# A change to a kernel

A Trainium2 kernel in raw Bass. Each change is traced through the code before it is run; then its result is given, and at the end why.

## The inputs

From the reference program:

~~~python
D_MODEL = 2048
BATCH = 1
SEQ = 256
DEPTH = 1
D_MIX = D_MODEL
D_LRU = D_MIX // 2
D_RWKV = D_MIX - D_LRU
LRU_HEADS = 8
LRU_HEAD_DIM = D_LRU // LRU_HEADS
CONV_WIDTH = 4
LRU_C = 8.0
RWKV_HEAD_DIM = 64
RWKV_HEADS = D_RWKV // RWKV_HEAD_DIM
DECAY_LORA = 64
AAA_LORA = 64
GATE_LORA = 160
RWKV_COLS = 3 * D_RWKV + DECAY_LORA + AAA_LORA + GATE_LORA
IN_COLS = 2 * D_LRU + RWKV_COLS
PEER_HEADS = 8
PEER_NKEYS = 128
PEER_EXPERTS = PEER_NKEYS * PEER_NKEYS
PEER_DQ = 256
PEER_DHALF = PEER_DQ // 2
PEER_TOPK = 16
PEER_BLOCK = 128
NORM_EPS = 1e-6
GN_EPS = 64e-5
kernel_name = "hybrid_rglru_rwkv7_peer"
~~~

The reference program's inputs, by name, type and shape:

~~~text
x: float32 [1, 256, 2048]
norm1_g: float32 [1, 2048]
w_in: float32 [1, 2048, 5408]
conv_w: float32 [1, 4, 1024]
conv_b: float32 [1, 1024]
lru_wa: float32 [1, 8, 128, 128]
lru_ba: float32 [1, 1024]
lru_wi: float32 [1, 8, 128, 128]
lru_bi: float32 [1, 1024]
lru_lambda: float32 [1, 1024]
rwkv_mu: float32 [1, 3360]
rwkv_w0: float32 [1, 1024]
rwkv_w2: float32 [1, 64, 1024]
rwkv_a0: float32 [1, 1024]
rwkv_a2: float32 [1, 64, 1024]
rwkv_g2: float32 [1, 160, 1024]
rwkv_k_k: float32 [1, 1024]
rwkv_k_a: float32 [1, 1024]
rwkv_r_k: float32 [1, 16, 64]
rwkv_lnx_w: float32 [1, 1024]
rwkv_lnx_b: float32 [1, 1024]
w_out: float32 [1, 2048, 2048]
norm2_g: float32 [1, 2048]
peer_wq: float32 [1, 2048, 2048]
peer_keys: float32 [1, 8, 2, 128, 128]
peer_u: float32 [1, 16384, 2048]
peer_v: float32 [1, 16384, 2048]
normf_g: float32 [2048]
~~~

## The kernel

This version passes the check below. Parts that the changes do not touch are left out, as marked.

~~~python
from contextlib import ExitStack
import numpy as np
import concourse.bass as bass
from concourse import mybir
F32 = mybir.dt.float32
F32R = mybir.dt.float32r
U32 = mybir.dt.uint32
BF16 = mybir.dt.bfloat16
ALU = mybir.AluOpType
ACT = mybir.ActivationFunctionType
AX_X = mybir.AxisListType.X
P = 128
SEQ = 256
# ... lines 14 to 16 left out
PIECE = 1024
# ... lines 18 to 22 left out
NKEY = 128
HEADS = 8
TOPK = 16
NR = 5
# ... lines 27 to 49 left out
N_Q = KC
N_U = NKEY
N_V = NKEY
N_QUAD = NKEY // 4
T_OUT = N_IN
T_Q = T_OUT + N_OUT
T_U = T_Q + N_Q
T_V = T_U + N_U
N_MASK = 10
TOPK_TILE = 96
ROOM = [{0, 1, 2, 3, 4, 6, 7, 8, 9}] * 3 + [{2, 3, 4, 6, 7, 8, 9}]
SUM_ORDER = [(t, 2 * half + j) for half in range(2) for t in range(NT2) for j in range(2)]
U_EXP = 50
U_FIRST = 65
DD = 1472
DS = D - DD
# ... lines 66 to 79 stand in the diff
MU = {t: {"r": 0, "k": CT, "v": 2 * CT, "lora": 3 * CT}[ORDER[t][0]] + ORDER[t][1] for t in SHIFTED}
MARKS = [range(9, 18), range(18, 27), range(27, 36), range(36, N_IN)]
RWKV_JOBS = ["zw", "za", "gate", "ss", "kb", "bsum", "vt", "bt", "kt",
             "m1_0", "m1_1", "m3_0", "m3_1", "m2_0", "m2_1"]
for _lv in range(1, 6):
    RWKV_JOBS += [f"y{_lv}_0", f"y{_lv}_1"]
    for _half in range(2):
# ... lines 87 to 89 left out
def psum_plan():
# ... lines 91 to 112 left out
    for t in range(N_U):
        names.append(("tile", T_U + t, t % NR))
    for i in range(3):
        names.append(("idx", i, NR + i))
    names += [("peer", i, i) for i in range(8)]
    uses, plan = [0] * 8, {}
    for name, i, bank in names:
# ... lines 120 to 122 left out
PLAN = psum_plan()
def full_counts():
    counts, out = [0] * 8, {}
    for (name, i), (bank, _) in PLAN.items():
# ... lines 127 to 131 left out
def hybrid_layer_kernel(nc, a, out):
    ctx = ExitStack()
    with ctx:
        sems = {}
        def sem(name):
            if name not in sems:
                sems[name] = ctx.enter_context(nc.semaphore(name))
            return sems[name]
        base = [16512]
        def at(name, shape, dt, offset):
            return nc.alloc_sbuf_tensor_at(name, shape, dt, offset=offset)
        def place(name, shape, dt=F32):
            size = 4 * int(np.prod(shape[1:]))
            t = at(name, shape, dt, base[0])
            base[0] += (size + 31) // 32 * 32
            return t
        raw_at = base[0]
        raw = [place(f"raw{i}", [P, PIECE]) for i in range(NR)]
        lo = [at(f"lo{i}", [P, PIECE], F32R, raw_at + 4 * PIECE * i) for i in range(NR)]
        hi = [place(f"hi{i}", [P, PIECE], F32R) for i in range(NR)]
# ... lines 152 to 161 left out
        xpad = at("xpad", [P, SEQ + 3], F32, idx_at + 1024)
        diag = [at(f"diag{i}", [P, P], F32, idx_at + o) for i, o in enumerate((448, 2080))]
# ... lines 164 to 168 left out
        identb = at("identb", [P, P], BF16, end)
        assert end + 256 <= nc.sbuf_usable_end, (end, nc.sbuf_usable_end)
        def ar(name, first, shape, dt=F32):
            assert first + int(np.prod(shape[1:])) * (2 if dt == BF16 else 4) // 4 <= ARENA_F, name
            return at(name, shape, dt, ARENA + 4 * first)
        Zq = ar("Zq", 0, [P, N_QUAD, SEQ, 4])
# ... lines 175 to 256 left out
        jrow = ar("jrow", TK + 3584, [P, NT2, PICKS], BF16)
        rowf = ar("rowf", TK + 3712, [P, NT2, PICKS])
        row_ids = at("row_ids", [P, NT2, PICKS], U32, mshift_at)
        wgt = at("wgt", [P, SEQ], F32, mshift_at + 1024)
        vraw = [at(f"vraw{i}", [P, DD], F32, raw_at + 4 * DD * i) for i in range(V_RAWS)]
        vlo = [at(f"vlo{i}", [P, DD], F32R, raw_at + 4 * DD * i) for i in range(V_RAWS)]
# ... lines 263 to 274 stand in the diff
                    raw_at + 4096 * (NR + slots[i // 2]) + 2048 * (i % 2)) for i in range(N_CAST)]
        a_hi = [at(f"a_hi{i}", [P, 4, SEQ], F32R, raw_at + 43008 + 4096 * i) for i in range(2)]
        a_lo = [at(f"a_lo{i}", [P, 4, SEQ], F32R, raw_at + 51200 + 4096 * i) for i in range(2)]
        got = [at(f"got{i}", [P, DS], F32, raw_at + 59392 + 4 * DS * ((i + 3) % N_GATHER))
               for i in range(N_GATHER)]
        wT = at("wT", [P, NT2, PICKS], F32, raw_at + 4 * DD * V_RAWS)
        assert 4 * DD * V_RAWS + 1024 <= 24576 and 24576 + 4 * DD * V_HIS <= 43008
        assert 59392 + 4 * DS * 3 >= 65536 + 768 and 59392 + 4 * DS * N_GATHER <= 73728
        madeJ = [ar(f"madeJ{i}", 30720 + 512 * i, [P, TOK4, P]) for i in range(3)]
        madeI = [ar(f"madeI{i}", 32256 + 256 * i, [P, TOK4, P], BF16) for i in range(2)]
# ... lines 285 to 289 left out
        ps = ctx.enter_context(nc.psum_tensor("ps", [P, 8, 512], F32))
        jrow_dram = nc.dram_tensor("jrow_spill", (SEQ, PICKS), BF16, kind="Internal").ap()
        x2_dram = nc.dram_tensor("x2_spill", (P, NT2 * D), F32, kind="Internal").ap()
        oneJ_dram = nc.dram_tensor("oneJ_spill", (N_TOK4, P, TOK4 * P), F32, kind="Internal").ap()
        oneI_dram = nc.dram_tensor("oneI_spill", (N_TOK4, P, TOK4 * P), BF16, kind="Internal").ap()
        def pick_bank(g):
            return ps[:, (0, 1, 5)[g % 3]]
        def gate_bank(g):
            return ps[:, 2 + g % 3]
# ... lines 299 to 305 stand in the diff
            else:
                k = g % N_ONEI
                eng.wait_ge(sem(f"oneI_in{k}"), 16 * (g // N_ONEI + (1 if k >= N_FIRST else 0)))
        def wait_jcast(eng, g):
            c = g * TOK4 // BC_TOK
            eng.wait_ge(sem(f"jcast_in{c % N_CAST}"), 16 * (c // N_CAST + 1))
        def cast_tokens(g):
            return jcast[g * TOK4 // BC_TOK % N_CAST][:, TOK4 * g % BC_TOK:TOK4 * g % BC_TOK + TOK4]
# ... lines 314 to 316 left out
        free = [sem(f"bank_free{i}") for i in range(8)]
        raw_in = [sem(f"raw_in{i}") for i in range(NR)]
        hi_done, lo_done, mm_done = sem("hi_done"), sem("lo_done"), sem("mm_done")
# ... lines 320 to 331 left out
        def bank(name, i):
            return ps[:, PLAN[name, i][0]]
        def freed(name, i):
            return free[PLAN[name, i][0]]
        def wait_full(eng, name, i):
            b, n = PLAN[name, i]
            if name == "tile":
                eng.wait_ge(mm_done, 2 * i + 2)
            else:
                eng.wait_ge(full[b], FULLS[name, i])
        def wait_free(eng, name, i):
            b, n = PLAN[name, i]
            if n:
                eng.wait_ge(free[b], n)
        def wait_read(eng, name, i):
            b, n = PLAN[name, i]
            eng.wait_ge(free[b], n + 1)
        def wait_raw(eng, n, it=0, step=2 * NR):
            eng.wait_ge(raw_in[n % NR], it * (16 * step // NR) + 16 * (n // NR + 1))
        def wait_slot(eng, n, it=0, step=2 * NR):
            eng.wait_ge(mm_done, it * step + (n - NR + 1))
# ... lines 353 to 358 left out
        def _(sync):
            xv = a["x"].rearrange("o (t p) d -> p (o t) d", p=P)
            for t in range(NT2):
                for q in range(2):
                    part = slice(PIECE * q, PIECE * q + PIECE)
                    sync.dma_start(x_sb[:, t, part], xv[:, t, part]).then_inc(sem(f"x_in{t}_{q}"), 16)
# ... lines 365 to 367 left out
            def load(n, src):
                if n >= NR:
                    sync.wait_ge(mm_done, n - NR + 1)
                sync.dma_start(raw[n % NR][:, :], src).then_inc(raw_in[n % NR], 16)
# ... lines 372 to 381 left out
            for t in range(N_U):
                for half in range(2):
                    load(2 * (T_U + t) + half, a["peer_u"][t, half])
            def load_v(k):
                i, half = k // 2, k % 2
                cols_v = slice(PIECE * half, PIECE * half + N_V_COLS[half])
                sync.wait_ge(mm_done, 2 * T_V + max(k - 2 * V_RAWS + 1, 0))
                sync.dma_start(vraw[i % V_RAWS][:, cols_v], a["peer_v"][i, :, cols_v]).then_inc(
                    sem(f"v_in{k % (2 * V_RAWS)}"), 16)
            def load_one_i(g):
                if g < N_FIRST:
# ... lines 393 to 395 left out
                if g >= N_FIRST + N_ONEI:
                    sync.wait_ge(sem("oneG_made"), g - N_ONEI + 1)
                sync.dma_start(oneI[g % N_ONEI][:, :, :].rearrange("p t i -> p (t i)"),
                               oneI_dram[g]).then_inc(sem(f"oneI_in{g % N_ONEI}"), 16)
            def load_one_j(g):
                if g >= N_ONEJ:
                    sync.wait_ge(sem("gates_made"), g - N_ONEJ + 1)
                sync.dma_start(oneJ[g % N_ONEJ][:, :, :].rearrange("p t j -> p (t j)"),
                               oneJ_dram[g]).then_inc(sem(f"oneJ_in{g % N_ONEJ}"), 16)
            for i in range(3):
                sync.wait_ge(sem(f"oneJ_out{i}"), 16 * ((N_TOK4 - i + 2) // 3))
            for i in range(2):
                sync.wait_ge(sem(f"oneI_out{i}"), 16 * (N_TOK4 // 2))
            sync.wait_ge(mm_done, 2 * T_V - 4)
            for g in range(N_FIRST):
                load_one_i(g)
            sync.wait_ge(mm_done, 2 * T_V)
            for s in range(N_TOK4 + S_LAG - 3):
                if s == 0:
                    load_one_i(N_FIRST)
                    load_one_i(N_FIRST + 1)
                if S_LAG - 3 <= s < N_TOK4 + S_LAG - 3:
                    load_one_j(s - S_LAG + 3)
                if N_FIRST + 2 <= s + 2 < N_TOK4:
# ... lines 420 to 439 left out
        def _(pool):
            pool.wait_ge(mm_done, 2)
# ... lines 442 to 446 left out
            pool.wait_ge(mm_done, 6)
            pool.dma_start(blk, a["consts"][:, 2 * P:3 * P]).then_inc(sem("blk_in"), 16)
            for q in range(2):
                rows = slice(CHUNK * q, CHUNK * q + CHUNK)
# ... lines 451 to 454 left out
            pool.wait_ge(mm_done, 12)
# ... lines 456 to 472 left out
            for g in range(N_TOK4):
# ... lines 474 to 479 left out
            def cast_rows(c):
                if c < N_CAST:
                    pool.wait_ge(mm_done, 2 * T_V - 4 + c // 2)
                else:
                    for q in range(2):
                        pool.wait_ge(sem(f"oneJT_made{q}"), c - N_CAST + 1)
                pool.dma_start(jcast[c % N_CAST][:, :, :].rearrange("p t e -> p (t e)"),
                               jrow_dram[c * BC_TOK:(c + 1) * BC_TOK].rearrange(
# ... lines 488 to 499 stand in the diff
            def gather(k):
# ... lines 501 to 508 stand in the diff
                    out=got[k % N_GATHER][:, :], out_offset=None, in_=v_rows,
                    in_offset=bass.IndirectOffsetOnAxis(ap=row_ids[:, t, e:e + 1], axis=0),
                    element_offset=DD).then_inc(
                    sem(f"got_in{k % N_GATHER}"), 16)
            pool.wait_ge(sem("jrow_out"), 32)
# ... lines 514 to 524 stand in the diff
                    q = (k - 128) // 8
                    pool.wait_ge(sem("alo_done"), 6 + q // 2)
                    t, part = q // 4, slice(q % 4 * (DD // 4), (q % 4 + 1) * (DD // 4))
                    pool.dma_start(xr[:, t, part], x2_dram[:, t * D:(t + 1) * D][:, part]).then_inc(
                        sem("rows_in"), 16)
                if k >= 192 and k % 8 == 0 and k < 224:
                    q = (k - 192) // 8
# ... lines 532 to 536 left out
        def _(act):
# ... lines 538 to 540 left out
            def hi_piece(n, it=0, step=2 * NR):
                wait_raw(act, n, it, step)
                if n >= NR:
                    wait_slot(act, n, it, step)
                nc.scalar.activation(hi[n % NR][:, :], raw[n % NR][:, :], ACT.Copy).then_inc(hi_done, 1)
# ... lines 546 to 549 left out
            def squares(x, sq_out, cuts, wait_sum):
                for q, (t, j) in enumerate(SUM_ORDER):
# ... lines 552 to 577 left out
            def result(t):
# ... lines 579 to 581 left out
                if kind == "xb":
                    if c:
                        act.wait_ge(sem("conv_done"), c)
                    nc.scalar.activation(xpad[:, 3:3 + SEQ], pb, ACT.Copy).then_inc(freed("tile", t), 1)
                elif kind == "gate":
                    nc.scalar.activation(gate[:, c], pb, ACT.Gelu_apprx_tanh).then_inc(
                        freed("tile", t), 1)
# ... lines 589 to 612 left out
            for g in range(GROUPS):
# ... lines 614 to 625 left out
                ins.then_inc(freed("zw", g), 1)
# ... lines 627 to 630 left out
                ins.then_inc(freed("za", g), 1)
                wait_full(act, "gate", g)
                nc.scalar.activation(gT[:, :, :].rearrange("p c t -> p (c t)"), bank("gate", g),
                                     ACT.Copy).then_inc(freed("gate", g), 1)
# ... lines 635 to 643 left out
                nc.scalar.activation(kn[:, :], bank("ss", g)[:, 0:8], ACT.Sqrt).then_inc(
                    freed("ss", g), 1)
                m(2)
                m(3)
                for name, dst in (("vt", Vt), ("bt", Bt), ("kt", Kt)):
                    wait_full(act, name, g)
                    nc.scalar.activation(dst[:, :, :, :].rearrange("p c k t -> p (c k t)"),
                                         bank(name, g), ACT.Copy).then_inc(freed(name, g), 1)
                m(4)
                for lv in range(1, 6):
                    for half in range(2):
                        for name, dst in (("t", Tm), ("tt", TT)):
                            job = f"{name}{lv}_{half}"
                            if (job, g) not in PLAN:
                                continue
                            wait_full(act, job, g)
                            nc.scalar.activation(
                                dst[:, 4 * half:4 * half + 4].rearrange("p a b -> p (a b)"),
                                bank(job, g)[:, 0:4 * CHUNK], ACT.Copy).then_inc(freed(job, g), 1)
                for c in range(4):
                    rows = slice(64 * (c % 2), 64 * (c % 2) + 64)
                    wait_full(act, f"r{c}", g)
                    nc.scalar.activation(Rm[rows, :, :].rearrange("p a b -> p (a b)"),
                                         bank(f"r{c}", g)[rows, 0:256], ACT.Copy).then_inc(
                        freed(f"r{c}", g), 1)
# ... lines 669 to 684 left out
            for c in range(CT):
# ... lines 686 to 688 left out
                nc.scalar.activation(li[:, c], bank("lru", c)[:, SEQ:2 * SEQ], ACT.Tanh, scale=0.5,
                                     bias=hbi[:, c:c + 1]).then_inc(freed("lru", c), 1)
# ... lines 691 to 712 left out
            def scores_out(t):
                wait_full(act, "sub", t)
                nc.scalar.activation(sub[:, :, t, :], bank("sub", t)[:, 0:2 * P].rearrange(
                    "p (a b) -> p a b", a=2), ACT.Copy).then_inc(freed("sub", t), 1)
            for t in range(N_Q):
                hi_piece(2 * (T_Q + t) + 2)
                hi_piece(2 * (T_Q + t) + 3)
                if t >= 2:
                    scores_out(t - 2)
                wait_full(act, "tile", T_Q + t)
                nc.scalar.activation(qT[t % 2][:, :], bank("tile", T_Q + t)[:, 0:SEQ], ACT.Copy).then_inc(
                    freed("tile", T_Q + t), 1)
# ... lines 725 to 733 stand in the diff
                    hi_piece(2 * (T_U + i) + 2)
                    hi_piece(2 * (T_U + i) + 3)
                if i == 4 * 30:
                    for q in range(3):
                        act.wait_ge(sem(f"oneJ_out{q}"), 16 * ((N_TOK4 - q + 2) // 3))
                    for q in range(2):
                        act.wait_ge(sem(f"oneI_out{q}"), 16 * (N_TOK4 // 2))
# ... lines 741 to 743 left out
                if i:
                    scores_in(i - 1)
# ... lines 746 to 749 left out
                if i == U_FIRST:
                    for q in range(3):
                        wait_full(act, "idx", q)
                        nc.scalar.activation(idxT[:, q], bank("idx", q)[:, 0:SEQ], ACT.Copy).then_inc(
                            freed("idx", q), 1)
            def v_hi(k):
                i, half = k // 2, k % 2
                cols_v = slice(PIECE * half, PIECE * half + N_V_COLS[half])
                act.wait_ge(sem(f"v_in{k % (2 * V_RAWS)}"), 16 * (k // (2 * V_RAWS) + 1))
                act.wait_ge(mm_done, 2 * T_V + max(k - 2 * V_HIS + 1, 0))
                nc.scalar.activation(vhi[i % V_HIS][:, cols_v], vraw[i % V_RAWS][:, cols_v],
# ... lines 761 to 768 stand in the diff
                    sem("far_made"), 1)
                act.wait_ge(sem("far_made"), g // 2 + 1)
                nc.scalar.activation(one_jt(g)[:, :, :], one_jt(g)[:, :, :], ACT.Relu, scale=-1.0,
                                     bias=one_c).then_inc(sem("oneJT_made1"), 1)
            def gates_in(g):
                act.wait_ge(sem("gates_made"), g + 1)
                nc.scalar.activation(
                    Zq[:, :, TOK4 * g:TOK4 * g + TOK4, :].rearrange(
                        "p q t k -> p q (t k)").rearrange("p q (k t) -> p q k t", k=4),
                    gate_bank(g).rearrange("p (t q k) -> p q k t", t=TOK4, k=4), ACT.Copy).then_inc(
                    sem("gates_placed"), 1)
            def weights_turned(t):
                act.wait_ge(sem("wT_out"), t + 1)
                nc.scalar.activation(wT[:, t], sum_bank(t)[:, 0:P], ACT.Copy).then_inc(
# ... lines 783 to 796 stand in the diff
                if s in (54, 58):
                    v_hi((s - 54) // 4)
                if s == 64:
                    act.wait_ge(sem("oneJT_made0"), N_TOK4 // 2)
                if 64 <= s < 68:
                    v_hi(s - 62)
            def act_hi(q, part=slice(0, 4)):
                if q >= 2:
                    act.wait_ge(mm_done, 2 * T_V + 8 * (q - 1))
                nc.scalar.activation(
                    a_hi[q % 2][:, part, :].rearrange("p k (g t) -> p k g t", t=TOK4),
                    Zq[:, q].rearrange("p t k -> p (t k)").rearrange(
                        "p (g k t) -> p k g t", k=4, t=TOK4)[:, part], ACT.Copy).then_inc(
                    sem("ahi_done"), 1)
            act.wait_ge(sem("gates_made"), N_TOK4)
            act.wait_ge(sem("gates_placed"), N_TOK4)
            for k in range(4):
                act_hi(0, slice(k, k + 1))
# ... lines 815 to 840 left out
            for j in range(2):
                part = slice(512 * j, 512 * j + 512)
                ins = nc.scalar.activation(xg[:, part], xg[:, part], ACT.Copy, scale=rs[:, 1:2])
            ins.then_inc(sem("xg_done"), 1)
        @block.vector
        def _(dve):
# ... lines 847 to 855 left out
            def out_of(ins, name, i):
                ins.then_inc(freed(name, i), 1)
                wait_read(dve, name, i)
            def lo_piece(n, it=0, step=2 * NR):
                dve.wait_ge(hi_done, it * step + (n + 1))
                V.tensor_tensor(lo[n % NR][:, :], raw[n % NR][:, :], hi[n % NR][:, :].bitcast(F32),
# ... lines 862 to 873 left out
            def sum_squares(i):
                dve.wait_ge(sem("squares_done"), 8 * i)
                V.tensor_reduce(ssq, ssq8.rearrange("p (t j) -> p t j", t=NT2), AX_X,
                                ALU.add).then_inc(sem("ssq_done"), 1)
            def turned_lo(job, gain):
                for j in range(8):
# ... lines 880 to 884 left out
                    ins.then_inc(freed(job, j), 1)
# ... lines 886 to 890 left out
            for t in range(NT2):
                dve.wait_ge(sem(f"x_in{t}_0"), 16)
                link(V.tensor_tensor_reduce(
                    out=x_sq[:, t, 0:PIECE], in0=x_sb[:, t, 0:PIECE], in1=x_sb[:, t, 0:PIECE], scale=1.0,
                    scalar=0.0, op0=ALU.mult, op1=ALU.add, accum_out=ssq8[:, 2 * t:2 * t + 1]))
                dve.wait_ge(sem("x_squared"), t + 1)
                V.tensor_tensor(ssq[:, t:t + 1], ssq8[:, 2 * t:2 * t + 1], ssq8[:, 2 * t + 1:2 * t + 2],
                                ALU.add).then_inc(sem("row_sum"), 1)
# ... lines 899 to 910 left out
            ts(omu, colr("mu"), -1.0, 1.0, ALU.mult, ALU.add)
            link(ts(oka, colr("k_a"), -1.0, 1.0, ALU.mult, ALU.add))
            V.tensor_copy(identb[:, :], ident[:, :])
            for q in range(2):
                rows = slice(CHUNK * q, CHUNK * q + CHUNK)
# ... lines 916 to 918 left out
            def result(t):
                kind, c = ORDER[t]
                if kind == "xb":
                    wait_read(dve, "tile", t)
                    link(ts(xc[:, c], xpad[:, 3:3 + SEQ], col("conv_w", 3 * CT + c), col("conv_b", c),
                            ALU.mult, ALU.add))
                    link(stt(xc[:, c], xpad[:, 2:2 + SEQ], col("conv_w", 2 * CT + c), xc[:, c],
                             ALU.mult, ALU.add))
                    link(stt(xc[:, c], xpad[:, 1:1 + SEQ], col("conv_w", CT + c), xc[:, c],
                             ALU.mult, ALU.add))
# ... lines 929 to 969 left out
            for g in range(GROUPS):
# ... lines 971 to 995 left out
                for c in range(2):
                    link(ts(k2[:, c], aT[:, c], cg("k_a", c), oka[:, 2 * g + c:2 * g + c + 1],
                            ALU.mult, ALU.add))
# ... lines 999 to 1028 left out
                for par in range(2):
                    mine = slice(4 * par, 4 * par + 4)
# ... lines 1031 to 1038 left out
                    V.tensor_tensor(Tm[:, mine, :], Tm[:, mine, :], mask_b(idc[:, :], 4), ALU.add)
                    mark(V.tensor_tensor(TT[:, mine, :], TT[:, mine, :], mask_b(idc[:, :], 4), ALU.add),
# ... lines 1041 to 1053 left out
                for c in range(4):
                    rows = slice(64 * (c % 2), 64 * (c % 2) + 64)
# ... lines 1056 to 1069 left out
                    if c % 2:
# ... lines 1071 to 1074 left out
                        link(V.tensor_reduce(gsum[:, t], yp, AX_X, ALU.add))
                        out_of(stt(yd, gsum[:, t].unsqueeze(2).broadcast_to([P, 4, 64]), -1.0 / 64, yp,
                                   ALU.mult, ALU.add), f"yc{t}", g)
                        link(V.tensor_tensor(ysq[:, :, :], yd, yd, ALU.mult))
                        mark(V.tensor_reduce(gvar[:, t], ysq[:, :, :], AX_X, ALU.add),
# ... lines 1080 to 1086 left out
                for c in range(2):
                    ins = ts(yT[:, c], bank("yt", g)[:, c * SEQ:(c + 1) * SEQ], cg("lnw", c),
                             cg("lnb", c), ALU.mult, ALU.add)
                out_of(ins, "yt", g)
                link(V.tensor_tensor(yT[:, :, :], yT[:, :, :], bon[:, :, :], ALU.add))
# ... lines 1092 to 1102 left out
            link(stt(li[:, :, :], li[:, :, :], 1.0, xc[:, :, :], ALU.add, ALU.mult))
# ... lines 1104 to 1107 left out
            mark(stt(lt[:, :, :], lr[:, :, :], 1.0, lt[:, :, :], ALU.add, ALU.mult), "om_done", 1)
# ... lines 1109 to 1111 left out
            for c in range(CT):
                link(V.tensor_tensor_scan(lr[:, c], la[:, c], li[:, c], 0.0, ALU.mult, ALU.add))
# ... lines 1114 to 1121 left out
            lo_out(13, 2 * N_OUT + 1)
            dve.wait_ge(sem("x2_in"), 16)
            for q, (t, j) in enumerate(SUM_ORDER):
                dve.wait_ge(mm_done, 2 * T_Q - 1 + q // 4)
                xs = x2[:, t, j * 512:(j + 1) * 512]
                V.tensor_tensor(xs, xs, bank("out", 4 * t + j), ALU.add).then_inc(
                    freed("out", 4 * t + j), 1)
# ... lines 1129 to 1138 stand in the diff
                if n % 2 and i >= 0:
                    z_add(i)
            for n in range(2 * T_Q + 2, 2 * T_U + 2):
                lo_piece(n)
            def top16(vals, idx, src, tmp):
                return [lambda: (link(V.max(vals[:, 0:8], src)),
                                 link(V.max_index(idx[:, 0:8], vals[:, 0:8], src))),
# ... lines 1146 to 1148 left out
            def head_steps(h, t):
# ... lines 1150 to 1152 left out
                def sums():
                    link(V.tensor_copy(sif[:, t, :, h, :], tk_si[:, :, :]))
                    link(V.tensor_tensor(
                        tk_cand[:, :, :], tk_sv[:, 0].unsqueeze(2).broadcast_to([P, TOPK, TOPK]),
                        tk_sv[:, 1].unsqueeze(1).broadcast_to([P, TOPK, TOPK]), ALU.add))
# ... lines 1158 to 1169 left out
            piece = 2 * T_U + 2
# ... lines 1171 to 1183 left out
            for t in range(NT2):
                for p in range(2):
# ... lines 1186 to 1197 left out
                    def total(t=t, p=p):
                        link(V.tensor_reduce(sel[:, t, p], oneh[:, :, :], AX_X, ALU.add))
                    steps += [one_hot, keys, total]
                def row_numbers(t=t):
                    V.tensor_copy(jrow[:, t], sel[:, t, 1]).then_inc(sem("jrow_made"), 1)
                    link(stt(rowf[:, t], sel[:, t, 0], float(NKEY), sel[:, t, 1], ALU.mult, ALU.add))
# ... lines 1204 to 1206 left out
            def softmax():
                dve.wait_ge(sem("best_exp"), 1)
                for t in range(NT2):
                    link(V.tensor_reduce(sm[:, t], best[:, t], AX_X, ALU.add))
# ... lines 1211 to 1216 left out
            last = 2 * (T_U + U_FIRST) + 2
# ... lines 1218 to 1222 left out
            assert U_EXP <= piece // 2 - T_U + 2 and piece + 4 <= last, (piece // 2 - T_U, last)
# ... lines 1224 to 1227 left out
            link(V.tensor_tensor_reduce(out=tk_s[:, :], in0=ident[:, :], in1=iota[:, :], scale=1.0,
                                        scalar=0.0, op0=ALU.mult, op1=ALU.add, accum_out=p_number))
            link(ts(minus_p, p_number, -1.0, None, ALU.mult))
            V.memset(one_c, 1.0).then_inc(sem("p_made"), 1)
            def one_hots(g):
                tok = slice(TOK4 * g, TOK4 * g + TOK4)
                for made, out_name, q, n in ((madeJ, "oneJ", 1, 3), (madeI, "oneI", 0, 2)):
                    if g >= n:
                        dve.wait_ge(sem(f"{out_name}_out{g % n}"), 16 * (g // n))
                    V.tensor_tensor(
                        made[g % n][:, :, :], idxT[:, q, tok].unsqueeze(2).broadcast_to([P, TOK4, P]),
                        iota[:, :].unsqueeze(1).broadcast_to([P, TOK4, P]), ALU.is_equal).then_inc(
                        sem("madeJ" if q else "madeI"), 1)
            made = 0
            for n in range(last, 2 * T_V):
# ... lines 1243 to 1247 left out
                if n > last + 1 and made < N_TOK4 and (n % 2 or tile_n % 3 == 0):
                    one_hots(made)
                    made += 1
            assert made == N_TOK4
            for i in range(N_U - 3, N_U - 1):
                z_add(i)
            def v_lo(k):
                i, half = k // 2, k % 2
                cols_v = slice(PIECE * half, PIECE * half + N_V_COLS[half])
                dve.wait_ge(hi_done, 2 * T_V + k + 1)
                V.tensor_tensor(vlo[i % V_RAWS][:, cols_v], vraw[i % V_RAWS][:, cols_v],
# ... lines 1259 to 1266 stand in the diff
                    sem("oneJT_made0"), 1)
            def chosen(g):
                dve.wait_ge(sem("picks_out"), g + 1)
                wait_one_i(dve, g)
                pb = pick_bank(g).rearrange("p (t i) -> p t i", t=TOK4)
                V.tensor_tensor(pb, pb, one_i(g)[:, :, :], ALU.mult).then_inc(
                    sem("picks_chosen"), 1)
            def summed(g):
                dve.wait_ge(sem("picks_chosen"), g + 1)
                V.tensor_reduce(wgt[:, TOK4 * g:TOK4 * g + TOK4],
# ... lines 1277 to 1298 stand in the diff
                    a_lo[q % 2][:, part, :].rearrange("p k (g t) -> p k g t", t=TOK4),
                    Zq[:, q].rearrange("p t k -> p (t k)").rearrange(
                        "p (g k t) -> p k g t", k=4, t=TOK4)[:, part],
                    a_hi[q % 2][:, part, :].bitcast(F32).rearrange("p k (g t) -> p k g t", t=TOK4),
                    ALU.subtract).then_inc(sem("alo_done"), 1)
            def picked(k):
                t, e = k // PICKS, k % PICKS
# ... lines 1306 to 1314 stand in the diff
            for k in range(2 * V_HIS, 2 * N_V):
                v_lo(k)
                done = k - 2 * V_HIS
                if done % 8 == 7 and done // 8 + 2 < N_QUAD:
                    act_lo(done // 8 + 2)
                for _ in range(2 if done % 40 == 39 else 1):
# ... lines 1321 to 1324 left out
            def add_dense(t, j):
                dve.wait_ge(mm_done, 2 * (T_V + N_V) - 1 + t)
                xs = xr[:, t, V_CUTS[j]:V_CUTS[j + 1]]
                V.tensor_tensor(xs, xs, ps[:, 3 * t + j, 0:V_CUTS[j + 1] - V_CUTS[j]], ALU.add).then_inc(
                    sem("xr_done"), 1)
            def row_sum(t):
                dve.wait_ge(sem("squares_done"), 8 + (5 if t == 0 else 8))
                V.tensor_reduce(ssq[:, t:t + 1], ssq8[:, 4 * t:4 * t + 4], AX_X, ALU.add).then_inc(
# ... lines 1333 to 1336 left out
            def scaled_out(t, xs, part):
                stt(xs, xs, rs[:, t:t + 1], gf[:, part], ALU.mult, ALU.mult).then_inc(
# ... lines 1339 to 1344 left out
            scaled_out(0, sums[:, 0], slice(DD, D))
            scaled_out(0, xr[:, 0, 0:PIECE], slice(0, PIECE))
            scaled_out(0, xr[:, 0, PIECE:DD], slice(PIECE, DD))
            dve.wait_ge(sem("xr_done"), 6)
            for j in range(2):
                part = slice(512 * j, 512 * j + 512)
                V.tensor_tensor(xg[:, part], xr[:, 1, part], gf[:, part], ALU.mult).then_inc(
# ... lines 1352 to 1355 left out
            scaled_out(1, sums[:, 1], slice(DD, D))
            scaled_out(1, xr[:, 1, PIECE:DD], slice(PIECE, DD))
        @block.tensor
        def _(pe):
            def mm(o, lhsT, rhs, start, stop):
                return nc.tensor.matmul(o, lhsT, rhs, start=start, stop=stop, skip_group_check=True)
            def project(n, o, turning=None):
                half = n % 2
                for k in range(8):
# ... lines 1365 to 1367 left out
                    wh, wl = (w[n % NR][:, k * P:(k + 1) * P] for w in (hi, lo))
                    mm(o, wh, hT_hi[:, kc], half == 0 and k == 0, False)
                    mm(o, wh, hT_lo[:, kc], False, False)
                    ins = mm(o, wl, hT_hi[:, kc], False, half == 1 and k == 7)
                ins.then_inc(mm_done, 1)
            def tile_part(t, half, first, last):
# ... lines 1374 to 1379 left out
                for k in range(first, last):
                    kc = 8 * half + k
                    wh, wl = (w[n % NR][:, k * P:(k + 1) * P] for w in (hi, lo))
                    mm(o, wh, hT_hi[:, kc], kc == 0, False)
                    mm(o, wh, hT_lo[:, kc], False, False)
                    ins = mm(o, wl, hT_hi[:, kc], False, kc == 15)
                if last == 8:
                    ins.then_inc(mm_done, 1)
# ... lines 1388 to 1393 left out
            def wide_tile(t):
                wait_free(pe, "tile", t)
                for half in range(2):
                    n = 2 * t + half
                    pe.wait_ge(lo_done, n + 1)
                    for k in range(8):
                        kc = 8 * half + k
                        wh, wl = (w[n % NR][:, k * P:(k + 1) * P] for w in (hi, lo))
                        mm(bank("tile", t).rearrange("p (a t) -> p a t", a=2), wh, hT[:, :, kc],
                           kc == 0, False)
                        ins = mm(bank("tile", t)[:, 0:SEQ], wl, hT_hi[:, kc], False, kc == KC - 1)
                    ins.then_inc(mm_done, 1)
            def rows_out(n, act_hi, act_lo, banks, start, stop):
                for t in range(NT2):
                    ah, al = (x[:, t * P:(t + 1) * P] for x in (act_hi, act_lo))
                    for w, lhsT, s, e in ((hi[n % NR], ah, start, False), (lo[n % NR], ah, False, False),
                                          (hi[n % NR], al, False, stop)):
                        for j in range(2):
                            ins = mm(banks(t, j), lhsT, w[:, j * 512:(j + 1) * 512], s, e)
                ins.then_inc(mm_done, 1)
            def turn(i, job, rows):
                pe.wait_ge(sem("diag_done"), 2 * i + 2)
                for j in range(8):
                    wait_free(pe, job, j)
                    for c in range(2):
                        for t in range(NT2):
                            kc = 2 * j + c
                            ins = mm(bank(job, j)[:, c * SEQ + t * P:c * SEQ + (t + 1) * P],
                                     rows[:, t, kc * P:(kc + 1) * P], diag[t][:, :],
                                     c == 0 and t == 0, c == 1 and t == 1)
                    ins.then_inc(full[PLAN[job, j][0]], 1)
            for t in range(NT2):
                pe.wait_ge(sem("diag_done"), t + 1)
                for j in range(8):
                    if t == 0:
                        wait_free(pe, "x1", j)
                    for c in range(2):
                        kc = 2 * j + c
                        ins = mm(bank("x1", j)[:, c * SEQ + t * P:c * SEQ + (t + 1) * P],
                                 x_sb[:, t, kc * P:(kc + 1) * P], diag[t][:, :],
                                 c == 0 and t == 0, c == 1 and t == 1)
                    if t:
                        ins.then_inc(full[PLAN["x1", j][0]], 1)
# ... lines 1437 to 1442 left out
            for g in range(GROUPS):
# ... lines 1444 to 1452 left out
                def done(ins, name):
                    ins.then_inc(full[PLAN[name, g][0]], 1)
# ... lines 1455 to 1569 left out
                def by_blocks(o, lhs, rhs, first, last):
                    for hl in range(4):
                        for q in range(2):
                            rows = half_rows(q)
                            ins = mm(o[rows, CHUNK * hl:CHUNK * hl + CHUNK], lhs(rows, head(hl)),
                                     rhs(rows, hl), first and hl == 0, last and hl == 3)
                    return ins
                for c in range(4):
                    rows, t = half_rows(c % 2), c // 2
                    tok = slice(64 * c, 64 * c + 64)
                    def values(part, hl):
                        return Vt[part, hl // 2, t, 64 * (hl % 2):64 * (hl % 2) + 64]
                    o = job(f"r{c}")
                    if c % 2 == 0:
                        ins = by_blocks(o, lambda part, n: L2[part, n + t, 0], values, True, False)
                    if c:
                        wait_read(pe, f"st{c - 1}", g)
                        for ct in range(2):
                            ins = mm(o[rows, ct * P:(ct + 1) * P], ARt[:, 0, ct, tok],
                                     ST[c % 2][:, ct], False, c % 2 == 1)
                    done(ins, f"r{c}")
                    if c % 2 == 0:
                        oy = job(f"yc{t}")
                        by_blocks(oy, lambda part, n: L2[part, n + t, 1], values, True, False)
                    if c:
                        for ct in range(2):
                            mm(oy[rows, ct * P:(ct + 1) * P], ARt[:, 1, ct, tok], ST[c % 2][:, ct],
                               False, False)
                    if c < 3:
                        o = job(f"st{c}")
                        for ct in range(2):
                            mm(o[:, ct * P:(ct + 1) * P], Kt[rows, ct, t], Vt[rows, ct, t], ct == 0, False)
                        if c:
                            mm(o[:, 0:256], ident[:, :], ST[c % 2][:, :, :].rearrange("p c q -> p (c q)"),
# ... lines 1604 to 1606 left out
                    for hl in range(4):
                        ins = mm(osa[rows, 64 * hl:64 * hl + 64], TT[rows, head(hl) + t], Rm[rows, hl],
# ... lines 1609 to 1613 left out
                    if c < 3:
                        for ct in range(2):
                            ins = mm(o[:, ct * P:(ct + 1) * P], Bt[rows, ct, t],
# ... lines 1617 to 1619 left out
                    if c % 2:
                        done(by_blocks(oy, lambda part, n: L1[part, n + t, 1],
                                       lambda part, hl: SA[part, t, hl], False, True), f"yc{t}")
# ... lines 1623 to 1632 left out
            def lru_gates(c):
                wait_free(pe, "lru", c)
                for q in range(2):
                    ins = mm(bank("lru", c)[:, q * SEQ:(q + 1) * SEQ], wai[:, q, c], xc[:, c],
                             q == 0, q == 1)
                ins.then_inc(full[PLAN["lru", c][0]], 1)
# ... lines 1639 to 1662 left out
            def key_scores(t):
# ... lines 1664 to 1666 left out
                for tt in range(NT2):
                    ins = mm(bank("sub", t)[:, tt * P:(tt + 1) * P], qT[t % 2][:, tt * P:(tt + 1) * P],
                             keysT[:, t], tt == 0, tt == 1)
                ins.then_inc(full[PLAN["sub", t][0]], 1)
# ... lines 1671 to 1675 left out
            for i in range(N_U):
                if i == U_FIRST:
                    pe.wait_ge(sem("sel_done"), 1)
                    for q in range(3):
# ... lines 1680 to 1683 left out
                        ins.then_inc(full[PLAN["idx", q][0]], 1)
                wide_tile(T_U + i)
            def picks(g):
                pe.wait_ge(sem(f"oneJT_made{g % 2}"), g // 2 + 1)
                if g >= 3:
                    pe.wait_ge(sem("picks_summed"), g - 2)
                for k in range(TOK4):
                    ins = mm(pick_bank(g)[:, k * P:(k + 1) * P], one_jt(g)[:, k],
                             Zq[:, :, TOK4 * g + k, :], k == 0, k == TOK4 - 1)
                ins.then_inc(sem("picks_out"), 1)
            def gates(g):
                pe.wait_ge(sem(f"oneJ_in{g % N_ONEJ}"), 16 * (g // N_ONEJ + 1))
                pe.wait_ge(sem("oneG_made"), g + 1)
# ... lines 1697 to 1712 stand in the diff
                    gates(s - S_LAG)
            weights_out(0)
            weights_out(1)
            pe.wait_ge(sem("gates_placed"), N_TOK4)
            pe.wait_ge(sem("picks_summed"), N_TOK4)
            def dense(i, t, chunks):
                ah, al = (x[(i // 4) % 2][:, i % 4, t * P:(t + 1) * P] for x in (a_hi, a_lo))
                for w, lhsT, s, e in ((vhi[i % V_HIS], ah, i == 0, False),
                                      (vlo[i % V_RAWS], ah, False, False),
                                      (vhi[i % V_HIS], al, False, i == N_V - 1)):
                    for j in chunks:
                        first, end = V_CUTS[j], V_CUTS[j + 1]
                        ins = mm(ps[:, 3 * t + j, 0:end - first], lhsT, w[:, first:end], s, e)
                return ins
            for i in range(N_V - 1):
                pe.wait_ge(sem("alo_done"), i + 1 if i < 4 else 4 + i // 4)
                for half in range(2):
                    pe.wait_ge(lo_done, 2 * (T_V + i) + half + 1)
                    for t in range(NT2):
                        ins = dense(i, t, range(2 * half, 2 + half))
                    ins.then_inc(mm_done, 1)
            pe.wait_ge(lo_done, 2 * (T_V + N_V))
            for t in range(NT2):
                dense(N_V - 1, t, range(3)).then_inc(mm_done, 1)
# ... lines 1737 to 1759 left out
def kernel(**inputs):
# ... lines 1761 to 1767 left out
    for t, (kind, c) in enumerate(ORDER):
        first = starts[kind] + c * P
        part = w_in[:, first:first + P]
        padded[:, t * P:t * P + part.shape[1]] = part
# ... lines 1772 to 1797 left out
~~~

## The check

Each version is built for the chip and then run in the instruction-level simulator with its race detector on. The run must end, and the outputs must be finite and agree with the reference within bounds. A version can fail by a data race, a semaphore race, a deadlock, NaN or inf, wrong values, a read of memory that it has not written, or a refusal by the build. The simulator fills memory that was never written with NaN and refuses most reads of bytes that still belong to an earlier tile.

## Change 1, to the kernel above

~~~diff
--- before.py
+++ after.py
@@ -66,14 +66,15 @@
 N_V_COLS = (PIECE, DD - PIECE)
 V_CUTS = (0, 512, 1024, DD, D)
 TOK4 = 4
+LAST_TOKENS = (slice(0, 64), slice(64, SEQ))
 N_TOK4 = SEQ // TOK4
-S_LAG = 8
+S_LAG = 6
 BC_TOK = 8
 N_BC = SEQ // BC_TOK
 N_GATHER = 6
 V_RAWS, V_HIS = 4, 3
 V_FIRST, V_EVERY = 10, 6
-N_ONEJ, N_ONEI = 4, 10
+N_ONEJ, N_ONEI, N_ONEG = 4, 10, 4
 N_FIRST, N_CAST = 4, 4
 PICKS = HEADS * TOPK
 SHIFTED = [t for t, (kind, _) in enumerate(ORDER) if kind in ("lora", "r", "k", "v")]
@@ -263,12 +264,13 @@
         vhi = [at(f"vhi{i}", [P, DD], F32R, raw_at + 24576 + 4 * DD * ((i + 2) % V_HIS))
                for i in range(V_HIS)]
         oneJ = [at(f"oneJ{i}", [P, TOK4, P], F32, raw_at + 43008 + 2048 * i) for i in range(N_ONEJ)]
-        oneG = [at(f"oneG{i}", [P, TOK4, P], F32, raw_at + 51200 + 2048 * i) for i in range(2)]
+        oneG = [at(f"oneG{i}", [P, TOK4, P], F32, raw_at + o)
+                for i, o in enumerate((51200, 53248, 69632, 71680))]
         oneI = [at(f"oneI{i}", [P, TOK4, P], BF16, raw_at + 55296 + 1024 * i) for i in range(N_ONEI)]
         oneJT = [at(f"oneJT{i}", [P, TOK4, P], F32, raw_at + 65536 + 2048 * i) for i in range(2)]
-        slots = [(2 * T_V - back) % NR for back in (5, 4)]
-        first_jt = [at(f"first_jt{i}", [P, TOK4, P], F32, raw_at + 4096 * slots[1] + 2048 * i)
-                    for i in range(2)]
+        slots = [(2 * T_V - back) % NR for back in (5, 4, 3)]
+        first_jt = [at(f"first_jt{i}", [P, TOK4, P], F32, raw_at + 4096 * slots[1 + i // 2] + 2048 * (i % 2))
+                    for i in range(N_FIRST)]
         first_i = [at(f"first_i{i}", [P, TOK4, P], BF16, raw_at + 4096 * slots[0] + 1024 * i)
                    for i in range(N_FIRST)]
         jcast = [at(f"jcast{i}", [P, BC_TOK, P], BF16,
@@ -299,7 +301,7 @@
         def one_i(g):
             return first_i[g] if g < N_FIRST else oneI[g % N_ONEI]
         def one_jt(g):
-            return first_jt[g] if g < 2 else oneJT[g % 2]
+            return first_jt[g] if g < N_FIRST else oneJT[g % 2]
         def wait_one_i(eng, g):
             if g < N_FIRST:
                 eng.wait_ge(sem("firstI_in"), 16 * N_FIRST)
@@ -488,12 +490,12 @@
                                    "t e -> (t e)").partition_broadcast(P)).then_inc(
                     sem(f"jcast_in{c % N_CAST}"), 16)
             def scaled(g):
-                pool.wait_ge(sem("w_done"), g // 4 + 1)
-                if g >= 2:
-                    pool.wait_ge(sem("gates_made"), g - 1)
+                pool.wait_ge(sem("w_done"), g // 2 + 1)
+                if g >= N_ONEG:
+                    pool.wait_ge(sem("gates_made"), g - N_ONEG + 1)
                 wait_one_i(pool, g)
                 nc.gpsimd.tensor_tensor(
-                    oneG[g % 2][:, :, :], one_i(g)[:, :, :],
+                    oneG[g % N_ONEG][:, :, :], one_i(g)[:, :, :],
                     wgt[:, TOK4 * g:TOK4 * g + TOK4].unsqueeze(2).broadcast_to([P, TOK4, P]),
                     ALU.mult).then_inc(sem("oneG_made"), 1)
             v_rows = a["peer_v"].rearrange("i j d -> (i j) d")
@@ -501,8 +503,6 @@
                 t, e = k // PICKS, k % PICKS
                 if k >= N_GATHER:
                     pool.wait_ge(sem("picks_used"), k - N_GATHER + 1)
-                elif k < 3:
-                    pool.wait_ge(sem("picks_out"), N_TOK4)
                 else:
                     pool.wait_ge(sem("gates_made"), N_TOK4)
                 pool.indirect_dma_start(
@@ -514,11 +514,11 @@
             pool.wait_ge(sem("rows_made"), 1)
             for c in range(N_CAST):
                 cast_rows(c)
-            for s in range(1, N_TOK4 + 7):
+            for s in range(1, N_TOK4 + 5):
                 if s % 2 and N_CAST <= (s + 7) // 2 < N_BC:
                     cast_rows((s + 7) // 2)
-                if s >= 7:
-                    scaled(s - 7)
+                if s >= 5:
+                    scaled(s - 5)
             for k in range(NT2 * PICKS):
                 gather(k)
                 if k >= 128 and k % 8 == 0 and k < 192:
@@ -725,9 +725,9 @@
             scores_out(N_Q - 2)
             scores_out(N_Q - 1)
             act.wait_ge(sem("x2_out"), 16)
-            def scores_in(i):
+            def scores_in(i, part=slice(0, SEQ)):
                 wait_full(act, "tile", T_U + i)
-                nc.scalar.activation(Zq[:, i // 4, :, i % 4], bank("tile", T_U + i)[:, 0:SEQ],
+                nc.scalar.activation(Zq[:, i // 4, part, i % 4], bank("tile", T_U + i)[:, part],
                                      ACT.Copy).then_inc(sem("z_in"), 1)
             for i in range(N_U):
                 if i < N_U - 1:
@@ -761,8 +761,10 @@
                                      ACT.Copy).then_inc(hi_done, 1)
             def one_hot_jt(g):
                 wait_jcast(act, g)
-                if g < 2:
-                    act.wait_ge(mm_done, 2 * T_V - 3)
+                if g < N_FIRST:
+                    act.wait_ge(mm_done, 2 * T_V - 3 + g // 2)
+                elif g < N_FIRST + 2:
+                    act.wait_ge(mm_done, 2 * T_V)
                 else:
                     act.wait_ge(sem("picks_out"), g - 1)
                 nc.scalar.activation(one_jt(g)[:, :, :], cast_tokens(g), ACT.Abs, bias=minus_p).then_inc(
@@ -783,14 +785,16 @@
                     sem("wT_in"), 1)
             act.wait_ge(sem("p_made"), 1)
             one_hot_jt(1)
-            scores_in(N_U - 1)
+            one_hot_jt(3)
+            for part in LAST_TOKENS:
+                scores_in(N_U - 1, part)
             for s in range(N_TOK4 + S_LAG + 1):
-                if s and s % 2 == 0 and s + 1 < N_TOK4:
-                    one_hot_jt(s + 1)
-                if s % 4 == 1 and 5 <= s <= N_TOK4 + 1:
-                    b = (s - 5) // 4
-                    act.wait_ge(sem("picks_summed"), 4 * b + 4)
-                    nc.scalar.activation(wgt[:, 16 * b:16 * b + 16], wgt[:, 16 * b:16 * b + 16],
+                if s % 2 == 0 and s >= 2 and s + 3 < N_TOK4:
+                    one_hot_jt(s + 3)
+                if s % 2 and 3 <= s <= N_TOK4 + 1:
+                    b = (s - 3) // 2
+                    act.wait_ge(sem("picks_summed"), 2 * b + 2)
+                    nc.scalar.activation(wgt[:, 8 * b:8 * b + 8], wgt[:, 8 * b:8 * b + 8],
                                          ACT.Gelu_apprx_tanh).then_inc(sem("gelu_done"), 1)
                 if s > S_LAG:
                     gates_in(s - S_LAG - 1)
@@ -1129,10 +1133,11 @@
             sum_squares(1)
             diagonals(1)
             turned_lo("x2", "g2")
-            def z_add(i):
-                dve.wait_ge(sem("z_in"), i + 1)
-                V.tensor_tensor(Zq[:, i // 4, :, i % 4], bank("tile", T_U + i)[:, SEQ:2 * SEQ],
-                                Zq[:, i // 4, :, i % 4], ALU.add).then_inc(freed("tile", T_U + i), 1)
+            def z_add(i, part=slice(0, SEQ), n=0):
+                dve.wait_ge(sem("z_in"), i + n + 1)
+                lo_part = slice(SEQ + part.start, SEQ + part.stop)
+                V.tensor_tensor(Zq[:, i // 4, part, i % 4], bank("tile", T_U + i)[:, lo_part],
+                                Zq[:, i // 4, part, i % 4], ALU.add).then_inc(freed("tile", T_U + i), 1)
             def u_lo(n):
                 lo_piece(n)
                 i = n // 2 - T_U - 3
@@ -1259,8 +1264,10 @@
                                 vhi[i % V_HIS][:, cols_v].bitcast(F32), ALU.subtract).then_inc(lo_done, 1)
             def one_hot_jt(g):
                 wait_jcast(dve, g)
-                if g < 2:
-                    dve.wait_ge(mm_done, 2 * T_V - 3)
+                if g < N_FIRST:
+                    dve.wait_ge(mm_done, 2 * T_V - 3 + g // 2)
+                elif g < N_FIRST + 2:
+                    dve.wait_ge(mm_done, 2 * T_V)
                 else:
                     dve.wait_ge(sem("picks_out"), g - 1)
                 ts(one_jt(g)[:, :, :], cast_tokens(g), p_number, None, ALU.is_equal).then_inc(
@@ -1277,22 +1284,24 @@
                                 pick_bank(g).rearrange("p (t i) -> p t i", t=TOK4), AX_X,
                                 ALU.add).then_inc(sem("picks_summed"), 1)
             one_hot_jt(0)
-            z_add(N_U - 1)
+            one_hot_jt(2)
+            for n, part in enumerate(LAST_TOKENS):
+                z_add(N_U - 1, part, n)
             for s in range(N_TOK4 + S_LAG):
                 if 1 <= s <= N_TOK4:
                     chosen(s - 1)
-                if s % 2 and s + 1 < N_TOK4:
-                    one_hot_jt(s + 1)
-                if s % 4 == 2 and 6 <= s <= N_TOK4 + 2:
-                    b = (s - 6) // 4
+                if s % 2 and s + 3 < N_TOK4:
+                    one_hot_jt(s + 3)
+                if s % 2 == 0 and 4 <= s <= N_TOK4 + 2:
+                    b = (s - 4) // 2
                     dve.wait_ge(sem("gelu_done"), b + 1)
-                    part = slice(16 * b, 16 * b + 16)
+                    part = slice(8 * b, 8 * b + 8)
                     V.tensor_tensor(wgt[:, part], wgt[:, part], idxT[:, 2, part], ALU.mult).then_inc(
                         sem("w_done"), 1)
                 if 1 <= s <= N_TOK4:
                     summed(s - 1)
-                if s >= 66:
-                    v_lo(s - 66)
+                if s >= N_TOK4 + 4:
+                    v_lo(s - N_TOK4 - 4)
             def act_lo(q, part=slice(0, 4), step=0):
                 dve.wait_ge(sem("ahi_done"), step + 1 if q == 0 else 4 + q)
                 V.tensor_tensor(
@@ -1306,9 +1315,14 @@
                 dve.wait_ge(sem(f"got_in{k % N_GATHER}"), 16 * (k // N_GATHER + 1))
                 mark(stt(sums[:, t], got[k % N_GATHER][:, :], wT[:, t, e:e + 1], sums[:, t], ALU.mult,
                          ALU.add), "picks_used", k + 1)
-            for k in range(4):
+            act_lo(0, slice(0, 1), 0)
+            v_lo(2)
+            v_lo(3)
+            for k in range(1, 4):
                 act_lo(0, slice(k, k + 1), k)
             act_lo(1)
+            v_lo(4)
+            v_lo(5)
             dve.wait_ge(sem("wT_in"), 2)
             dve.wait_ge(sem("sums_in"), 16)
             picks_done = 0
@@ -1697,16 +1711,20 @@
                 if g >= 3:
                     pe.wait_ge(sem("gates_placed"), g - 2)
                 for k in range(TOK4):
-                    ins = mm(gate_bank(g)[:, k * P:(k + 1) * P], oneJ[g % N_ONEJ][:, k], oneG[g % 2][:, k],
+                    ins = mm(gate_bank(g)[:, k * P:(k + 1) * P], oneJ[g % N_ONEJ][:, k],
+                             oneG[g % N_ONEG][:, k],
                              k == 0, k == TOK4 - 1)
                 ins.then_inc(sem("gates_made"), 1)
             def weights_out(t):
-                pe.wait_ge(sem("w_done"), 8 * t + 8)
+                pe.wait_ge(sem("w_done"), 16 * t + 16)
                 nc.tensor.transpose(sum_bank(t)[:, 0:P], wgt[:, t * P:(t + 1) * P],
                                     ident[:, :]).then_inc(sem("wT_out"), 1)
             for i in range(N_U - NR, N_U):
                 wait_read(pe, "tile", T_U + i)
             for s in range(N_TOK4 + S_LAG):
+                if TOK4 * s == LAST_TOKENS[1].start:
+                    b, n = PLAN["tile", T_U + N_U - 1]
+                    pe.wait_ge(free[b], n + 2)
                 if s < N_TOK4:
                     picks(s)
                 if s >= S_LAG:
~~~

### Trace

1. Hunks in order.
- Constants: `LAST_TOKENS` = tokens 0:64 and 64:256, `S_LAG` 8→6, `N_ONEG` = 4.
- `oneG` gets slots at raw_at+69632 and +71680; `slots` gets a third entry; `first_jt` grows to 4.
- `one_jt`: `first_jt` for g<4.
- Pool `scaled`: `w_done` g//2+1, `gates_made` g-3, slot g%4.
- `gather`: the `picks_out` branch goes; k<6 wait `gates_made` 64.
- Pool loop: `scaled(s - 5)`.
- ACT `scores_in` takes a token part; `z_in` gains one increment.
- ACT `one_hot_jt`: new `mm_done` waits; g runs three ahead; gelu in blocks of 8.
- DVE `z_add` takes part and n; bank of tile T_U+127, `free`.
- DVE `one_hot_jt`, `w_done` in blocks of 8, `v_lo(0..1)` in the loop, `v_lo(2..5)` among `act_lo`.
- PE: `oneG[g % 4]`, `w_done` 16t+16, an extra `free[b]` wait at s=16.

2. New `oneG` bytes. Slots 2 and 3 span 69632..73728. `oneJT` spans 65536..69632, `oneI` 55296..65536: no overlap. `got` (DS = 576, 2304 bytes each) spans 59392..73216 and overlaps them. The earliest gathers k<6 now all wait `gates_made` 64, after the last PE read of `oneG`; the removed `picks_out` wait is covered, since PE issues picks(63) at s=63 before gates(63) at s=69 and matmuls complete in order. Earlier users of these bytes above hi (40960) stand in lines 152–161, left out.

3. `scaled` ring. g=4 waits `gates_made` ≥1 (slot 0 read by gates(0)); g=63 waits ≥60, gates(59), slot 3. `w_done` g//2+1: g=0,1 need block 0 (tokens 0:8); g=63 needs 32, block 31. DVE makes blocks at even s 4..66, b=0..31: 32 increments. `weights_out(1)` waits 32, matching. ACT gelu at odd s 3..65 waits `picks_summed` 2b+2, groups 2b, 2b+1: correct coverage.

4. `first_jt` slots. Piece n=2·T_V−3 sits in raw slot `slots[2]`; `first_jt[2..3]` overwrite it. The wait for g=2,3 is `mm_done` ≥ 2·T_V−2, meaning pieces up to 2·T_V−3 have been consumed by `wide_tile`, which waited `lo_done`. No later `load` targets that slot (piece 2·T_V+2 does not exist). `vraw` reuses raw_at 0..23552 through `load_v`; its position in the sync loop is left out, but ACT's `v_hi(0)` at s=54 shows it is late.

5. `oneJT` reuse. g=4 (DVE, s=1) and g=5 (ACT, s=2) write 65536..69632 after `mm_done` 2·T_V. g=6 waits `picks_out` ≥5: picks(4) read slot 0. g=63 waits 62: picks(61), slot 1. Counts: DVE makes 0,2 then s=1..59 gives 4..62; ACT makes 1,3 then s=2..60 gives 5..63; 32 each, as `picks` expects g//2+1.

6. Deadlock in the steady loop? DVE at s=3 makes jt(6), needing picks(4). PE s=4 needs jt(4) (DVE s=1) and `picks_summed` ≥2, summed(1) at DVE s=2: met. In general DVE at odd s needs picks(s+1), which needs summed(s−2) (DVE s−1), jt(s+1) (DVE s−2), and gates(s−6) at PE step s. gates(s−6) needs scaled(s−6), needing block (s−7)/2, made at DVE s−3: earlier. ACT at even s needs picks(s+1): jt(s+1) from ACT s−2, summed(s−2) from DVE s−1, whose jt(s+2) needs picks(s); gates(s−6) needs `gates_placed` ≥ s−8, gates_in(s−9) at ACT s−2. `w_done` block (s−6)/2 at DVE s−2 needs gelu at ACT s−3. Pool at step p runs scaled(p−5) after cast_rows((p+7)/2), which needs jt up to g=p or p+1, made at steps p−2; those need picks(p−1), hence gates(p−8), scaled at pool p−3. No cycle appears here.

7. V pipeline. DVE s=68,69 run v_lo(0), v_lo(1); `hi_done` for them comes from ACT s=54, 58. v_hi(2..5) at ACT s=64..67 precede `act_hi`. `lo_done` increments remain in order k=0..5, then from 2·V_HIS=6. dense(1) waits `alo_done` 2 and `lo_done` +3,+4: v_lo(2,3) come before act_lo part 1, none waits on PE. act_lo(1) needs act_hi(1), no PE wait for q<2. Closed.

8. The split of the last score tile, bank b = PLAN["tile", T_U+127]. ACT:
`for part in LAST_TOKENS: scores_in(N_U - 1, part)`: first read `bank[:, 0:64]`, `z_in` 127→128; second read `bank[:, 64:256]`, `z_in` →129. The second has only `wait_full` (`mm_done`), already met.
DVE: `z_add(127, 0:64, 0)` waits `z_in` ≥128 and reads `bank[:, 256:320]`; `z_add(127, 64:256, 1)` waits ≥129.
Question: is DVE's first read ordered against ACT's second? DVE's first starts on the completion of ACT's first; ACT's second follows on its queue with no wait on `free[b]` or any DVE semaphore. Before the change ACT read the bank once, and DVE waited for that read. Now ScalarE reads columns 64:256 while VectorE reads 256:320, same bank, all four quadrants, nothing ordering them. The Trainium skill, PSUM — Partial Sum Buffer, states that two engines on one bank × quadrant at once collide, reads against reads and disjoint columns included, with wrong data for readers. `one_hot_jt(2)` before it could delay DVE, but it waits on jcast and `mm_done`, not on ACT's second read. The conflict stands unordered on every schedule.

9. PE after the split. `wait_read` on tile T_U+127 passes at `free[b]` n+1, after DVE's first part only; the second is awaited only at s=16. Banks: tile t uses t%5, so T_U+127 bank is (127)%5=2 by `names.append(("tile", T_U + t, t % NR))`. `gate_bank(0)` = bank 2, written by gates(0) at s=6, before the s=16 wait. Is it ordered after `z_add` part 2? gates(0) waits `oneG_made` 1 ← scaled(0) ← `w_done` 1 ← DVE s=4, issued after `z_add` part 2 on the DVE queue, whose wait on `z_in` 129 also covers ACT's read. That chain exists through FIFO completion on DVE. picks(0..15) read Zq tokens 0..63, written by part 1: covered by n+1. picks(16) waits n+2. Pick banks 0,1,5 differ from 2.

10. Weighing. Counts, rings and cycles close in steps 3–7 and 9. The remaining fault is step 8: ACT's read of bank 2 columns 64:256 and DVE's read of columns 256:320 have no semaphore between them, a PSUM bank conflict. Left-out users of 69632..73728 are a lesser unknown. The forecast is that the check stops on this bank conflict as a data race.

Verdict before the run: it fails with a data race (chance of passing: 27 in 100).

### Result

The version failed with a data race.

~~~text
PsumBankConflict: PSUM bank conflict (core 0): DVE READ(ps) and the earlier Activation READ(ps) both use PSUM bank 2, partitions 0-31, and nothing orders them: the earlier instruction is Activation instruction #847 and engine DVE is only synchronized with Activation instructions through #846.
Prior Instruction I-5593 : ACT Activation wait:S[mm_done]>=406 out=[dt.float32@Zq_76_set+32003:[[32768, 128], [4, 192]]] in=[dt.float32@ps_set+1088:[[4096, 128], [1, 192]], 0, 1, 0] func=ActivationFunctionType.Copy  update:S[z_in]++1
Current Instruction I-9881 : DVE TensorTensor wait:S[z_in]>=128 out=[dt.float32@Zq_76_set+31747:[[32768, 128], [4, 64]]] in=[dt.float32@ps_set+1280:[[4096, 128], [1, 64]], dt.float32@Zq_76_set+31747:[[32768, 128], [4, 64]]] op=AluOpType.add  update:S[bank_free2]++1
~~~

## Trying a fix

Step 8 found this fault: Activation instruction #847, the second `scores_in` (I-5593), and the first `z_add` (I-9881), whose `z_in` wait of 128 covers only #846, share bank 2. A repair must order them; making Activation wait for that `z_add` preserves the early start of `picks`.

~~~diff
--- before.py
+++ after.py
@@ -787,5 +787,7 @@
             one_hot_jt(1)
             one_hot_jt(3)
-            for part in LAST_TOKENS:
+            for n, part in enumerate(LAST_TOKENS):
+                if n:
+                    wait_read(act, "tile", T_U + N_U - 1)
                 scores_in(N_U - 1, part)
             for s in range(N_TOK4 + S_LAG + 1):
~~~

The four reads now alternate: Activation, DVE, Activation, DVE, each ordered by `z_in` or `bank_free2`. The first `z_add` needs only `z_in` 128, so the new wait closes no cycle, and no count changes. DVE's second increment of `bank_free2` follows the first and is harmless. The remaining risk is a fault hidden behind this one, likely in left-out lines: earlier users of the new `oneG` bytes, or the position of `load_v`. Chance of passing: 77 in 100.

The patched version passed the check.

The run confirms that the four reads are ordered with the new wait, and that the first fault hid no second one that the check can see; the patched version was not run on a chip. The patch cures the fault. It gives up the overlap of ACT's second read with DVE's first and keeps the early start of `picks`. No other printed place needs mending. The forecast's worry about `load_v` and the new `oneG` bytes rested on left-out lines; the check raised nothing there.

## Why change 1 failed

Two engines must not access one PSUM bank × quadrant at once, reads against reads and disjoint columns included; the message and the Trainium skill, PSUM — Partial Sum Buffer, agree. Where the two reads overlap in time, a chip is harmed too: that page reports a `PSUM_COLLISION` error and mostly wrong data for colliding readers. Before the change ACT read the bank once, and `z_add` waited for that read.

The trace in hindsight. The forecast was right, and step 8 decided it. Step 6 is false in "needs jt up to g=p or p+1, made at steps p−2": `cast_rows((p+7)/2)` waits for (p+1)/2 increments of each `oneJT_made`, which is jt(p−1) and jt(p). From p=5 on these are made at DVE s=p−4 and ACT s=p−3, earlier than traced, so the absence of a cycle stands. The clause after it, "those need picks(p−1), hence gates(p−8), scaled at pool p−3", is false with it: jt(p) waits for picks(p−2), hence gates(p−9), scaled at Pool step p−4. Step 2 left open the earlier users of 69632..73728, in left-out lines, and step 4 guessed `load_v`'s timing from `v_hi(0)`, which waits for the load and so does not show that the load is late. The patched version keeps both layouts and passes, which settles them for the check, not for the chip.

To carry over. When one engine's access to a PSUM bank is split into parts so that a second engine can start early, check that each later part and the second engine's access to the same bank and 32-partition quadrant are ordered, one way or the other; disjoint columns and read-only access do not make it safe.
